# A change to a kernel

A Trainium2 kernel in raw Bass. Each change is traced through the code before it is run; then its result is given, and at the end why.

## The inputs

From the reference program:

~~~python
D_MODEL = 1024
BATCH = 1
SEQ = 256
DEPTH = 1
NSA_HEADS = 8
NSA_KV_GROUPS = 2
NSA_HPG = NSA_HEADS // NSA_KV_GROUPS
NSA_HEAD_DIM = 64
CMP_LEN = 32
CMP_STRIDE = 16
CMP_HIDDEN = 256
SEL_BLOCK = 64
SEL_TOP_N = 16
N_LOCAL_SEL = 2
WINDOW = 512
Q_BLOCK = 128
RET_HEADS = 4
RET_QK_DIM = 128
RET_V_DIM = 256
RET_CHUNK = 128
ROPE_BASE = 10000.0
REL_BUCKETS = 32
REL_MAX_DIST = 128
N_GROUPS = 4
EXPERTS_PER_GROUP = 8
N_EXPERTS = N_GROUPS * EXPERTS_PER_GROUP
EXPERT_TOP_K = 2
EXPERT_FF = 256
EPS = 1e-6
NSA_Q_W = NSA_HEADS * NSA_HEAD_DIM
NSA_KV_W = NSA_KV_GROUPS * NSA_HEAD_DIM
RET_QK_W = RET_HEADS * RET_QK_DIM
RET_V_W = RET_HEADS * RET_V_DIM
SPLITS = (NSA_Q_W, 6 * NSA_KV_W, 3 * NSA_HEADS, RET_QK_W, RET_QK_W, RET_V_W, RET_V_W, D_MODEL, D_MODEL)
IN_PROJ_W = NSA_Q_W + 6 * NSA_KV_W + 3 * NSA_HEADS + 2 * RET_QK_W + 2 * RET_V_W + 2 * D_MODEL
kernel_name = 'hybrid_nsa_retention_hmoe_block'
_drawn_inputs = setup_inputs
def setup_inputs(seed: int = 0) -> dict:
    key = jax.random.key(seed)
    ks = jax.random.split(key, 24)
    f32 = jnp.float32
    def nrm(k, shape, scale):
        return jax.random.normal(k, shape, f32) * scale
    D = D_MODEL
    return {
        'x': nrm(ks[0], (BATCH, SEQ, D), 1.0),
        'rel_bias': nrm(ks[1], (REL_BUCKETS, NSA_HEADS), 0.5),
        'norm_mix': 1.0 + nrm(ks[2], (DEPTH, D), 0.01),
        'w_in': nrm(ks[3], (DEPTH, D, IN_PROJ_W), D ** -0.5),
        'cmp_pos_k': nrm(ks[4], (DEPTH, CMP_LEN, NSA_HEAD_DIM), 0.1),
        'cmp_k_w1': nrm(ks[5], (DEPTH, CMP_LEN * NSA_HEAD_DIM, CMP_HIDDEN), (CMP_LEN * NSA_HEAD_DIM) ** -0.5),
        'cmp_k_w2': nrm(ks[6], (DEPTH, CMP_HIDDEN, NSA_HEAD_DIM), CMP_HIDDEN ** -0.5),
        'cmp_pos_v': nrm(ks[7], (DEPTH, CMP_LEN, NSA_HEAD_DIM), 0.1),
        'cmp_v_w1': nrm(ks[8], (DEPTH, CMP_LEN * NSA_HEAD_DIM, CMP_HIDDEN), (CMP_LEN * NSA_HEAD_DIM) ** -0.5),
        'cmp_v_w2': nrm(ks[9], (DEPTH, CMP_HIDDEN, NSA_HEAD_DIM), CMP_HIDDEN ** -0.5),
        'ret_norm': 1.0 + nrm(ks[10], (DEPTH, RET_V_W), 0.01),
        'w_nsa_up': nrm(ks[11], (DEPTH, NSA_Q_W, D), NSA_Q_W ** -0.5),
        'w_ret_up': nrm(ks[12], (DEPTH, RET_V_W, D), RET_V_W ** -0.5),
        'w_out': nrm(ks[13], (DEPTH, D, D), D ** -0.5),
        'norm_ffn': 1.0 + nrm(ks[14], (DEPTH, D), 0.01),
        'w_router_group': nrm(ks[15], (DEPTH, D, N_GROUPS), D ** -0.5),
        'b_router_group': nrm(ks[16], (DEPTH, N_GROUPS), 0.01),
        'w_router_expert': nrm(ks[17], (DEPTH, D, N_EXPERTS), D ** -0.5),
        'b_router_expert': nrm(ks[18], (DEPTH, N_EXPERTS), 0.01),
        'moe_w_gate': nrm(ks[19], (DEPTH, N_EXPERTS, D, EXPERT_FF), D ** -0.5),
        'moe_w_up': nrm(ks[20], (DEPTH, N_EXPERTS, D, EXPERT_FF), D ** -0.5),
        'moe_w_down': nrm(ks[21], (DEPTH, N_EXPERTS, EXPERT_FF, D), EXPERT_FF ** -0.5),
        'norm_final': 1.0 + nrm(ks[22], (D,), 0.01),
    }
def setup_inputs(seed=0):
    import zlib
    import numpy as np
    out = dict(_drawn_inputs(seed))
    spreads = {}
    factors = {'norm_mix': 3.205,
     'cmp_pos_k': 23.311,
     'ret_norm': 37.26,
     'b_router_group': 40.152,
     'b_router_expert': 32.336,
     'norm_final': 180.055,
     'cmp_pos_v': 63.527,
     'norm_ffn': 8.0}
    for name, (base, spread) in spreads.items():
        noise = np.random.default_rng([zlib.crc32(name.encode()), seed]).standard_normal(out[name].shape)
        drawn = base * np.exp(spread * noise) if base else spread * noise
        out[name] = jnp.asarray(drawn.astype(out[name].dtype))
    for name, factor in factors.items():
        out[name] = (out[name] * factor).astype(out[name].dtype)
    return out
~~~

## The kernel

This version passes the check below. Parts that the changes do not touch are left out, as marked.

~~~python
from contextlib import ExitStack
import numpy as np
import concourse.bass as bass
from concourse import mybir
F32 = mybir.dt.float32
U32 = mybir.dt.uint32
ALU = mybir.AluOpType
ACT = mybir.ActivationFunctionType
AX = mybir.AxisListType.X
P = 128
D, S = 1024, 256
KT = D // P
TT = S // P
HEADS, GROUPS, HD = 8, 2, 64
PAIRS = HEADS // 2
CMP_LEN, CMP_STRIDE, CMP_HID = 32, 16, 256
# ... lines 17 to 19 left out
RH, RQ, RV = 4, 128, 256
# ... lines 21 to 27 left out
NVEC = 3 * KT + CMP_LEN
# ... lines 29 to 31 left out
NSLOT = 4
PARTS0 = 4
# ... lines 34 to 40 left out
def shape_tables():
# ... lines 42 to 47 left out
    ident = np.eye(P, dtype=np.float32)
# ... lines 49 to 53 left out
    rot = np.stack([np.concatenate([cos, cos], 1), np.concatenate([-sin, sin], 1)], 1)
    rot = rot.reshape(TT, P, 2, RQ).transpose(1, 0, 2, 3).reshape(P, -1)
# ... lines 56 to 60 left out
    mc = (t[:, None] - (np.arange(NC16) * CMP_STRIDE + CMP_LEN - 1)[None, :] >= 0).astype(np.float32)
    mc = mc.reshape(TT, P, NC16).transpose(1, 0, 2).reshape(P, -1)
    hm = (np.arange(P)[:, None] // NC16 == np.arange(HEADS)[None, :]).astype(np.float32)
    io = np.broadcast_to(np.arange(NE, dtype=np.float32), (P, NE))
    tri = (np.arange(P)[:, None] < np.arange(P)[None, :]).astype(np.float32)
    fold = np.tile(np.eye(C, dtype=np.float32), (P // C, 1))
    packed = np.concatenate([ident, ident[::-1], mc, hm, io, rot, dec, tri, fold], 1)
    return dict(buckets=buckets, packed=np.ascontiguousarray(packed))
C_ID, C_J = 0, P
C_MC = 2 * P
C_HM = C_MC + TT * NC16
C_IO = C_HM + HEADS
C_ROT = C_IO + NE
C_DEC = C_ROT + TT * 2 * RQ
# ... lines 75 to 84 stand in the diff
        + ["gr10", "gr11", "PT4.0", "PT4.1", "PT5.0", "PT5.1", "rTq0", "rTq1", "rTk0", "rTk1", "PV2"]
        + ["PT6.0", "PT6.1", "PT7.0", "PT7.1", "ga0", "PV3", "ST0", "ST1", "ST2", "ST3", "ga1", "ga2", "ga3"]
        + ["Y00", "Y01", "gb0", "Y10", "Y11", "gb1", "gb2"]
        + [f"yrT{i}" for i in range(4)] + ["gb3"] + [f"up{i}" for i in range(8)])
END_JOBS = [("out0", 4), ("out1", 5), ("out2", 6), ("x2T00", 0), ("x2T01", 1), ("route0", 3), ("out3", 7),
# ... lines 90 to 92 left out
SEG = dict(first=GATHER_N, body=BATCH_C + GATHER_N + DOWN_C, last=BATCH_C + DOWN_C)
SEG_BANK0 = dict(first=len(BATCH_C) % 4, body=0, last=0)
SEG_N = {s: [sum((i + SEG_BANK0[s]) % 4 == b for i in range(len(js))) for b in range(4)] for s, js in SEG.items()}
ROUND_N = [SEG_N["first"][b] + (NB - 1) * SEG_N["body"][b] + SEG_N["last"][b] for b in range(4)]
NBANK = 8
PLACE = {j: (i % NBANK, i // NBANK) for i, j in enumerate(JOBS)}
LAST_N = [len(range(b, len(JOBS), NBANK)) for b in range(NBANK)]
for _job, _b in END_JOBS:
    PLACE[_job] = (_b, LAST_N[_b])
    LAST_N[_b] += 1
LAST_USE = dict(kv0="vs", kv1="vwg", q="qT1", qr="qr1", kr="kr1", w1k="hpk", w1v="hpv", vr0="vr01", vr1="vr11",
                gr0="gr01", gr1="gr11", ga0="ga1", ga1="ga3", gb0="gb1", gb1="gb3",
                upn="up7", upr0="up7", upr1="up7", out0="out3", out1="out3")
def build(nc, a, out):
    with ExitStack() as ctx:
        def sb(name, shape, dt=F32):
            return ctx.enter_context(nc.sbuf_tensor(name, shape, dt))
        def sem(name):
            return ctx.enter_context(nc.semaphore(name))
        bank = [ctx.enter_context(nc.psum_tensor(f"bank{i}", [P, 512], F32)) for i in range(NBANK)]
        full = [sem(f"full{i}") for i in range(NBANK)]
        emptied = [sem(f"emptied{i}") for i in range(NBANK)]
        def ps(job):
            return bank[PLACE[job][0]]
        def is_full(job):
            b, n = PLACE[job]
            return full[b], n + 1
        def is_emptied(job):
            b, n = PLACE[job]
            return emptied[b], n + 1
        ring = sb("ring", [P, NSLOT * SLOT])
        x = sb("x", [P, TT, D])
        xs = sb("xs", [P, TT, D])
        def region(name, n=2048):
            return sb(name, [P, n])
# ... lines 128 to 130 left out
        hT = pair_a[:, 0:2048].rearrange("p (k t) -> p k t", k=KT)
        y = pair_a[:, 2048:4096].rearrange("p (t d) -> p t d", t=TT)
        vr = pair_b[:, 0:2048].rearrange("p (t d) -> p t d", t=TT)
        gr = pair_b[:, 2048:4096].rearrange("p (t d) -> p t d", t=TT)
# ... lines 135 to 141 stand in the diff
        q_and_ya = region("queries_and_attention")
        qT = q_and_ya[:, 0:1024].rearrange("p (a t) -> p a t", a=PAIRS)
        yaT = q_and_ya[:, 1024:2048].rearrange("p (a t) -> p a t", a=PAIRS)
        Kpad = r_kpad
        attention = region("attention_small")
        take_at = [0]
        def small(*shape):
            n = int(np.prod(shape))
# ... lines 150 to 152 left out
            return v.rearrange(f"p ({' '.join(names)}) -> p {' '.join(names)}", **dict(zip(names, shape)))
# ... lines 154 to 169 left out
        st = sb("st", [P, 256])
# ... lines 171 to 178 left out
        ones = sb("ones", [P, P])
        posm = sb("posm", [P, TT, NE])
        zeros = sb("zeros", [P, P])
# ... lines 182 to 187 left out
        rtmp = yaT[:, 0:2, :].rearrange("p a t -> p (a t)")
        bdram = nc.dram_tensor("bias_rows", (HEADS, 384), F32, kind="Internal").ap()
        ident = cst[:, C_ID:C_ID + P]
# ... lines 191 to 196 left out
        rot = cst[:, C_ROT:C_ROT + TT * 2 * RQ].rearrange("p (t s d) -> p t s d", t=TT, s=2)
        decay = cst[:, C_DEC:C_DEC + RH * S].rearrange("p (h i) -> p h i", h=RH)
        Tt = Tb[:, :].rearrange("p (h j) -> p h j", h=HEADS)
        yrT = Tb[:, :].rearrange("p (k t) -> p k t", k=KT)
        Kp = Kpad[:, :].rearrange("p (g s n) -> p g s n", g=GROUPS, s=2)
        STs = Kpad[:, 0:RH * 384].rearrange("p (h n) -> p h n", h=RH)
        prob = nsa[:, 0:3072].rearrange("p (h b n) -> p h b n", h=4, b=2)
        PT = nsa[:, 3072:6144].rearrange("p (h b n) -> p h b n", h=4, b=2)
        gate = nsa[:, 0:2 * KT * S].rearrange("p (w k t) -> p w k t", w=2, k=KT)
# ... lines 206 to 209 left out
        hg = m0[:, 768:1792].rearrange("p (k s) -> p k s", k=KT)
        gu_sb = m0[:, 1792:2816].rearrange("p (b n) -> p b n", b=2)
        o_sb = m0[:, 2816:3840].rearrange("p (h n) -> p h n", h=2)
        m1 = cst[:, C_ROT + D:C_ROT + D + 512].rearrange("p (a j f s) -> p a j f s", a=2, j=BE, f=2)
# ... lines 214 to 224 stand in the diff
        s_brow, s_out = sem("bias_rows_stored"), sem("out_stored")
# ... lines 226 to 232 stand in the diff
        s_Xb = sem("cmp_blocks_ready")
        s_cm, s_ce, s_pc = sem("cmp_max"), sem("cmp_exp"), sem("cmp_prob_ready")
        s_sg, s_gt = sem("branch_gates_tanh"), sem("swish_tanh")
        s_y = sem("ret_y_ready")
        s_mrg = sem("merged_ready")
        s_rm, s_re = sem("router_args"), sem("router_exps")
        s_gu = [sem(f"gate_up_loaded{j}") for j in range(BE)]
        s_dw = [[sem(f"down_half{h}_loaded{j}") for h in range(2)] for j in range(BE)]
        s_gu_res = [sem(f"resident_gate_up_loaded{j}") for j in range(NRES)]
        s_dw_res = [sem(f"resident_down_loaded{j}") for j in range(BE)]
        s_out1, s_out0_used = sem("out1_loaded"), sem("out0_used")
        s_sq, s_xn, s_xr, s_w = sem("squares_summed"), sem("x_normed"), sem("expert_input_done"), sem("selection_weights_ready")
        s_wr = sem("router_weights_scaled")
        s_nffn, s_nr = sem("ffn_norm_loaded"), sem("rounds_ready")
        s_sel, s_tanh = sem("selection_ready"), sem("expert_tanh")
        s_shift = sem("slots_shifted")
        s_hch = sem("expert_vector_chain")
        s_M, s_seed, s_sum, s_fsq = sem("membership_ready"), sem("sums_seeded"), sem("sums_complete"), sem("final_squares")
        s_fin, s_fq, s_flast = sem("final_ready"), sem("last_quarter_scaled"), sem("last_quarter_ready")
        def slot(block):
            if block == "out1":
                return pair_b[:, :]
            i = BLOCKS.index(block)
            return ring[:, (i % NSLOT) * SLOT:(i % NSLOT + 1) * SLOT]
        def loaded(block):
            if block == "out1":
                return s_out1, 16
            i = BLOCKS.index(block)
            return s_slot[i % NSLOT], 16 * (i // NSLOT + 1) + (16 * (PARTS0 - 1) if i % NSLOT == 0 else 0)
        def cols(block, n):
            return slot(block)[:, 0:KT * n].rearrange("p (k n) -> p k n", k=KT)
        w_in = a["w_in"][0].rearrange("(k p) n -> p k n", p=P)
        SRC = {
            "kv0": (w_in[:, :, 512:1024], 512), "kv1": (w_in[:, :, 1024:1304], 280), "q": (w_in[:, :, 0:512], 512),
            "qr": (w_in[:, :, 1304:1816], 512), "kr": (w_in[:, :, 1816:2328], 512),
            "vr0": (w_in[:, :, 2328:2840], 512), "vr1": (w_in[:, :, 2840:3352], 512),
            "gr0": (w_in[:, :, 3352:3864], 512), "gr1": (w_in[:, :, 3864:4376], 512),
            "ga0": (w_in[:, :, 4376:4888], 512), "ga1": (w_in[:, :, 4888:5400], 512),
            "gb0": (w_in[:, :, 5400:5912], 512), "gb1": (w_in[:, :, 5912:6424], 512),
        }
        for nm, src in (("w1k", "cmp_k_w1"), ("w1v", "cmp_v_w1")):
            SRC[nm] = (a[src][0].rearrange("(k p) n -> p k n", p=P), None)
        SRC["upn"] = (a["w_nsa_up"][0].rearrange("(k p) n -> p k n", p=P), None)
        for i in range(2):
            SRC[f"upr{i}"] = (a["w_ret_up"][0].rearrange("(k p) n -> p k n", p=P)[:, 4 * i:4 * i + 4, :], None)
            SRC[f"out{i}"] = (a["w_out"][0].rearrange("(k p) n -> p k n", p=P)[:, 4 * i:4 * i + 4, :], None)
# ... lines 279 to 284 left out
        def place(seg, job, r, b=0):
# ... lines 286 to 296 left out
        def step_out(*at):
            k, n = place(*at)
            return emptied[k], n + 1
# ... lines 300 to 303 left out
            with eng.If(left > 1):
                with eng.Fori(1, ROUNDS) as r:
                    with eng.If(r < left):
                        body(r)
# ... lines 308 to 316 stand in the diff
                    sp.wait_ge(*is_full(LAST_USE[BLOCKS[bi - NSLOT]]))
                src, n = SRC[b]
                dst = cols(b, n) if n else slot(b).rearrange("p (k n) -> p k n", k=src.shape[1])
# ... lines 320 to 326 stand in the diff
            load(3)
            sp.wait_ge(*is_emptied("btab"))
            sp.dma_start(bdram, etab[:, :]).then_inc(s_brow, 16)
            sp.wait_ge(s_brow, 16)
            for h in range(HEADS):
                src = bass.AP(bdram.tensor, h * 384, [[1, P], [1, S]])
                sp.dma_start(U[:, h * S:(h + 1) * S], src).then_inc(s_U[h], 16)
# ... lines 334 to 338 left out
            def load_gu(j, e):
                for w, v in enumerate((gate_v, up_v)):
                    sp.dma_start(GU[j][:, :, w, :], expert(v, j, e)).then_inc(s_gu[j], 16)
            def load_dw(js, e):
                for h in range(2):
                    for j in js:
                        cs = slice(h * 512, (h + 1) * 512)
                        sp.dma_start(DW[j][:, :, cs], expert(down_v[:, :, :, cs], j, e)).then_inc(s_dw[j][h], 16)
            def load_dw_res(j):
                sp.dma_start(DW_res[j], down_v[BE + j]).then_inc(s_dw_res[j], 16)
# ... lines 349 to 351 left out
            sp.wait_ge(*is_full("Y11"))
            load_dw((2, 3), 0)
            load_dw_res(0)
            sp.wait_ge(*is_full("PV3"))
            load_dw_res(3)
            load(BLOCKS.index("out0"))
            sp.wait_ge(s_y, TT)
            sp.dma_start(slot("out1").rearrange("p (k n) -> p k n", k=4), SRC["out1"][0]).then_inc(s_out1, 16)
            def vec(dst, src, s):
                sp.dma_start(dst, src.rearrange("(a n) -> a n", a=1).broadcast_to((P, D))).then_inc(s, 16)
            sp.wait_ge(*is_full("yrT3"))
            load_gu(0, 0)
            sp.wait_ge(*is_full("up7"))
# ... lines 365 to 368 left out
            for j in range(NRES):
                if j == 0:
                    sp.wait_ge(s_out0_used, 1)
                else:
                    sp.wait_ge(*is_full("out3"))
                for w, v in enumerate((gate_v, up_v)):
                    sp.dma_start(GU_res[j][:, :, w, :], v[BE + j]).then_inc(s_gu_res[j], 16)
            sp.wait_ge(s_seed, 1)
            sp.wait_ge(s_xn, TT)
            load_dw_res(1)
            sp.wait_ge(s_xr, TT)
            load_dw_res(2)
            def one_round(r):
                if not isinstance(r, int):
                    sp.wait_ge(*step_full("last", "O1.c", r - 1))
# ... lines 384 to 386 left out
                def behind(b, job):
                    sp.wait_ge(*step_full("body", job, r, b))
# ... lines 389 to 406 left out
            rounds(sp, one_round)
            for t in range(TT):
                for n in range(2):
                    if 2 * t + n < 3:
                        sp.wait_ge(s_fin, 2 * t + n + 1)
                    else:
                        sp.wait_ge(s_flast, 1)
                    sp.dma_start(out[0, t * P:(t + 1) * P, n * 512:(n + 1) * 512], xe[:, t, n * 512:(n + 1) * 512]).then_inc(s_out, 16)
            sp.wait_ge(s_out, 64)
# ... lines 416 to 421 stand in the diff
                pool.tensor_tensor(st[:, col + 32:col + 34], st[:, col:col + 2],
                                   st[:, 250:251].broadcast_to((P, 2)), ALU.pow).then_inc(s_rstd, 1)
            pool.memset(relb[:, :], 1.0).then_inc(s_relone, 1)
            rstd(1, 0)
            pool.memset(Kpad[:, :], 0.0)
            pool.memset(X[:, :, :, :], 0.0)
            pool.memset(Xb[:, :, :, :, :], 0.0)
# ... lines 429 to 436 stand in the diff
            pool.dma_start(wr[:, :, NG:NG + NE], a["w_router_expert"][0].rearrange("(k p) g -> p k g", p=P)).then_inc(s_rw, 16)
# ... lines 438 to 444 stand in the diff
                    for hi in range(2):
                        ins = pool.tensor_tensor(Xb[:, i, 8 * hi:8 * hi + 8, g, 0:NCMP], win[:, :, hi:hi + NCMP, 0],
                                                 vecT[:, 24 + 16 * i + 8 * hi:32 + 16 * i + 8 * hi].unsqueeze(2).broadcast_to((P, 8, NCMP)), ALU.add)
            ins.then_inc(s_Xb, 1)
            k = [0]
            def link(ins):
                k[0] += 1
                ins.then_inc(s_plg, 1)
                pool.wait_ge(s_plg, k[0])
            pool.wait_ge(*is_emptied("hidk"))
            pool.wait_ge(*is_emptied("hidv"))
            link(pool.tensor_tensor(hid2[:, :], hid[:, :], hid[:, :], ALU.mult))
            link(pool.tensor_scalar(hid2[:, :], hid2[:, :], 0.044715, 1.0, ALU.mult, ALU.add))
# ... lines 458 to 461 left out
            for n in range(2):
                for g in range(GROUPS):
                    c0 = 64 + n * 32 + g * 16
# ... lines 465 to 469 left out
            for t in range(TT):
                pool.wait_ge(s_rs, 6 + t)
                pool.tensor_tensor(st[:, 36 + t:37 + t], st[:, 4 + t:5 + t], st[:, 250:251], ALU.pow).then_inc(s_rstd, 1)
# ... lines 473 to 476 left out
            for t in range(TT):
                pool.wait_ge(s_rs, 8 + t)
                pool.tensor_tensor(st[:, 38 + t:39 + t], st[:, 6 + t:7 + t], st[:, 250:251], ALU.pow).then_inc(s_rstd, 1)
# ... lines 480 to 483 left out
        def _(pe):
            def begin(job):
                b, n = PLACE[job]
                if n > 0:
                    pe.wait_ge(emptied[b], n)
                return bank[b]
            def done(job, ins):
                ins.then_inc(full[PLACE[job][0]], 1)
            def have(*jobs):
                for j in jobs:
                    pe.wait_ge(*is_emptied(j))
            def mm(o, l, r, s, e):
                return nc.tensor.matmul(o, l, r, start=s, stop=e)
            def features(job, block, c0s, n=512):
                o = begin(job)
                pe.wait_ge(*loaded(block))
                for i, c0 in enumerate(c0s):
# ... lines 501 to 512 stand in the diff
                o = begin(job)
                for i, s in enumerate(srcs):
                    ins = nc.tensor.transpose(o[:, i * P:(i + 1) * P], s, ident)
                done(job, ins)
            def scores(t, h):
                j = f"S{t}.{h}"
                o = begin(j)
                w = (t + 1) * P
                for b in range(2):
                    ins = mm(o[:, b * S:b * S + w], qT[:, h // 2, t * P:(t + 1) * P],
                             Kp[:, h // 4, h % 2, b * S:b * S + w], True, True)
                done(j, ins)
# ... lines 525 to 528 left out
            def attend(pr):
                j = f"PV{pr}"
                have(*[f"PT{2 * pr + i}.{b}" for i in range(2) for b in range(2)])
                o = begin(j)
                g = pr // 2
                heads = [(2 * pr + i, o[i * HD:(i + 1) * HD, :]) for i in range(2)]
                for b, v in ((0, vsel), (1, vwin)):
                    for h, oo in heads:
                        mm(oo[:, 0:S], v[:, 0, g * HD:(g + 1) * HD], PT[:, h % 4, b, 0:S], b == 0, False)
                    for h, oo in heads:
                        mm(oo[:, P:S], v[:, 1, g * HD:(g + 1) * HD], PT[:, h % 4, b, S:384], False, False)
# ... lines 540 to 556 stand in the diff
            features("kwT", "kv1", (0,), 280)
            tokens("vwg", "kv1", (0, 1), 128, 152, 280)
            features("qT0", "q", (0, 128))
            features("qT1", "q", (256, 384))
            for i in range(HEADS):
                pe.wait_ge(s_U[i], 16)
# ... lines 563 to 570 stand in the diff
                scores(1, h)
            tokens("kr0", "kr", (0,), 0, 512)
            tokens("kr1", "kr", (1,), 0, 512)
            for h in range(2, 4):
                scores(0, h)
                scores(1, h)
            def compress_hidden(i, block):
                j = "hp" + "kv"[i]
                o = begin(j)
                pe.wait_ge(*loaded(block))
                w = slot(block).rearrange("p (l n) -> p l n", l=16)
# ... lines 582 to 596 left out
            pe.wait_ge(s_cst2, 16)
# ... lines 598 to 640 left out
            for s, nm in enumerate("qk"):
                for t in range(TT):
                    pe.wait_ge(*is_emptied(f"{nm}r{t}"))
# ... lines 644 to 731 left out
            for b in range(4, NBANK):
                pe.wait_ge(emptied[b], LAST_N[b])
            def add(q, l, r, s, e, w=512):
# ... lines 735 to 748 left out
            def steps(seg, r, b, weights):
                def start(job):
                    k, n = place(seg, job, r, b)
                    pe.wait_ge(emptied[k], n)
# ... lines 753 to 848 left out
            for q in range(4):
                ins = add(q, zeros[:, :], zeros[:, 0:1], False, True, 1)
            ins.then_inc(s_sum, 1)
        @block.scalar
        def _(act):
            def take(job):
                act.wait_ge(*is_full(job))
# ... lines 856 to 883 stand in the diff
            copy("vs", vsel[:, :, :], o[:, 0:2 * P].rearrange("p (t d) -> p t d", t=TT))
            o = take("vwg")
            copy("vwg", vwin[:, :, :], o[:, 0:304].rearrange("p (t d) -> p t d", t=TT))
            act.wait_ge(*is_emptied("vwg"))
            nc.scalar.activation(sg[:, :, :], vwin[:, :, P:P + 24], ACT.Tanh, scale=0.5).then_inc(s_sg, 1)
            for i in range(2):
                o = take(f"qT{i}")
                copy(f"qT{i}", qT[:, 2 * i:2 * i + 2, :], o[:, :].rearrange("p (a t) -> p a t", a=2), HD ** -0.5)
            for i in range(4):
                o = take(f"U{i}")
                copy(f"U{i}", Tb[:, i * 512:(i + 1) * 512], o[:, :])
# ... lines 895 to 902 left out
            def probs_out(h):
                for b in range(2):
                    o = take(f"PT{h}.{b}")
                    if h >= 4:
                        act.wait_ge(*is_full(f"PV{(h - 4) // 2}"))
                    copy(f"PT{h}.{b}", PT[:, h % 4, b, :], o[:, 0:384])
            def swish(t, n):
                o = take(f"gr{n}{t}")
                nc.scalar.activation(gr[:, t, n * 512:(n + 1) * 512], o[:, :], ACT.Tanh, scale=0.5).then_inc(s_gt, 1)
# ... lines 912 to 931 left out
            nc.scalar.activation(hid2[:, :], hid2[:, :], ACT.Tanh, scale=0.7978845608028654).then_inc(s_th, 1)
# ... lines 933 to 936 left out
            act.wait_ge(s_ms, 2)
            for g in range(GROUPS):
                for r in range(2):
                    nc.scalar.activation(Kc[r * HD:(r + 1) * HD, g, r, :], o[r * HD:(r + 1) * HD, g * 16:(g + 1) * 16],
                                         ACT.Copy, scale=0.5).then_inc(s_ac, 1)
# ... lines 942 to 974 left out
            act.wait_ge(*is_full("PV3"))
# ... lines 976 to 982 left out
            def squares(t, n):
                act.wait_ge(*is_emptied(f"out{2 * t + n}"))
                nc.scalar.activation(xe[:, t, n * 512:(n + 1) * 512], x[:, t, n * 512:(n + 1) * 512], ACT.Square,
                                     accum_out=st[:, 204 + 2 * t + n:205 + 2 * t + n]).then_inc(s_sq, 1)
            def normed(t):
                act.wait_ge(s_rstd, 6 + t)
                nc.scalar.activation(xe[:, t, :], x[:, t, :], ACT.Copy, scale=st[:, 36 + t:37 + t]).then_inc(s_xn, 1)
# ... lines 990 to 1007 left out
            def steps(seg, r, b):
                def out_of(job, dst, src=slice(0, 512)):
                    k, _ = place(seg, job, r, b)
                    act.wait_ge(*step_full(seg, job, r, b))
                    nc.scalar.activation(dst, bank[k][:, src], ACT.Copy).then_inc(emptied[k], 1)
                def gathered():
                    out_of("G0.n", hg[:, 0:4, :].rearrange("p k s -> p (k s)"))
                def tanh(j):
                    job = f"T{j}.c"
                    act.wait_ge(*step_full(seg, job, r, b))
                    nc.scalar.activation(th_sb[:, j, :, :].rearrange("p f s -> p (f s)"), bank[place(seg, job, r, b)[0]][:, 0:2 * C],
                                         ACT.Tanh, scale=0.5).then_inc(s_tanh, 1)
# ... lines 1020 to 1041 left out
            for q in range(3):
                nc.scalar.activation(m0[:, 512 * (q + 1):512 * (q + 2)], bank[4 + q][:, :], ACT.Square,
                                     accum_out=st[:, 210 + q:211 + q]).then_inc(s_fsq, 1)
            act.wait_ge(s_rstd, 9)
            nc.scalar.activation(xe[:, 1, 512:D], bank[7][:, :], ACT.Copy, scale=st[:, 39:40]).then_inc(s_fq, 1)
        @block.vector
        def _(dve):
            chain = [0]
            def link(ins):
                chain[0] += 1
                ins.then_inc(s_dv, 1)
                dve.wait_ge(s_dv, chain[0])
            V = nc.vector
            def take(job):
                dve.wait_ge(*is_full(job))
                return ps(job)
            def freed(job, ins):
# ... lines 1059 to 1082 stand in the diff
                for g in range(GROUPS):
                    src = o[g * HD:(g + 1) * HD, :].rearrange("p (v t) -> p v t", v=2)[:, :, par:S]
                    ins = V.tensor_copy(X[par * HD:(par + 1) * HD, :, g, 0:S - par], src)
            freed("kvcT", ins)
            for job, n0 in (("ksT", 0), ("kwT", S)):
                o = take(job)
                for par in range(2):
                    for g in range(GROUPS):
                        ins = V.tensor_copy(Kp[par * HD:(par + 1) * HD, g, par, n0:n0 + S], o[g * HD:(g + 1) * HD, 0:S])
# ... lines 1092 to 1108 stand in the diff
                        dve.wait_ge(*is_emptied(f"U{i}"))
                if h >= 4:
                    dve.wait_ge(*is_full(f"PT{h - 4}.1"))
                for t in range(TT):
                    j = f"S{t}.{h}"
                    o = take(j)
                    w = (t + 1) * P
                    for b in range(2):
                        dst = prob[:, h % 4, b, 0:P] if t == 0 else prob[:, h % 4, b, P:384]
                        ins = V.tensor_tensor_reduce(dst, o[:, b * S:b * S + w], Tt[:, h, S - w:S], 1.0, -3e38, ALU.add, ALU.max,
                                                     mx[:, t, h, b:b + 1])
                    freed(j, ins)
                for t in range(TT):
                    dve.wait_ge(*is_emptied(f"S{t}.{h}"))
                tsc(mneg[:, :, h, :], mx[:, :, h, :], -1.0, None, ALU.mult, ALU.bypass).then_inc(s_neg, 1)
            def scaled(h):
                dve.wait_ge(s_exp, h + 1)
                link(V.reciprocal(coef[:, :, h, :], sums[:, :, h, :]))
                link(V.tensor_tensor(coef[:, :, h, :], coef[:, :, h, :],
                                     sg[:, :, :].rearrange("p t (b h) -> p t b h", b=3)[:, :, 1:3, h], ALU.mult))
                for b in range(2):
                    for t in range(TT):
# ... lines 1131 to 1139 stand in the diff
            rotate("k", 1, 1)
            scaled(0)
            scaled(1)
            biased(2)
# ... lines 1144 to 1148 left out
            freed("cmpkv", V.scalar_tensor_tensor(Vc[:, :, :], o[:, 64:128].unsqueeze(1).broadcast_to((P, HEADS, HD)), 0.5,
                                                  headmask.unsqueeze(2).broadcast_to((P, HEADS, HD)), ALU.mult, ALU.mult))
# ... lines 1151 to 1163 left out
            dve.wait_ge(*is_emptied("Sc"))
# ... lines 1165 to 1197 left out
            for i, (t, hp) in enumerate(((0, 0), (0, 1), (1, 0), (1, 1))):
# ... lines 1199 to 1205 left out
                tsc(st[:, 8 + 4 * i:10 + 4 * i], st[:, 120:124].rearrange("p (a b) -> p b a", b=2)[:, 1, :], EPS, None,
                    ALU.add, ALU.bypass).then_inc(s_rs, 1)
                dve.wait_ge(s_rstd, 2 + i)
                if i == 0:
                    for q in range(4):
                        dve.wait_ge(*is_full(f"U{q}"))
# ... lines 1212 to 1215 left out
                if hp == 1:
                    for q in range(2):
                        dve.wait_ge(*is_emptied(f"Y{t}{q}"))
                    if t == 0:
                        for q in ("gr00", "gr01", "gr10", "gr11"):
                            dve.wait_ge(*is_emptied(q))
                    V.tensor_tensor(y[:, t, :], y[:, t, :], gr[:, t, :], ALU.mult).then_inc(s_y, 1)
# ... lines 1223 to 1228 left out
            for i in range(KT):
                o = take(f"up{i}")
                if i % 2 == 0:
                    for w in "ab":
                        dve.wait_ge(*is_emptied(f"g{w}{i // 2}"))
                V.scalar_tensor_tensor(gate[:, 0, i, :], gate[:, 0, i, :], 1.0, o[:, 0:S], ALU.add, ALU.mult)
                freed(f"up{i}", V.scalar_tensor_tensor(gate[:, 1, i, :], gate[:, 1, i, :], 1.0, o[:, S:2 * S], ALU.add, ALU.mult))
                dve.wait_ge(*is_emptied(f"up{i}"))
                V.tensor_tensor(gate[:, 0, i, :], gate[:, 0, i, :], gate[:, 1, i, :], ALU.add).then_inc(s_mrg, 1)
            dve.wait_ge(s_rw, 64)
            V.tensor_tensor(wr[:, :, :], wr[:, :, :], vecT[:, KT:2 * KT].unsqueeze(2).broadcast_to((P, KT, NG + NE)), ALU.mult).then_inc(s_wr, 1)
# ... lines 1240 to 1243 left out
            def variance(t):
                dve.wait_ge(s_sq, 2 * t + 2)
                link(V.tensor_tensor(st[:, 200 + t:201 + t], st[:, 204 + 2 * t:205 + 2 * t], st[:, 205 + 2 * t:206 + 2 * t], ALU.add))
                tsc(st[:, 4 + t:5 + t], st[:, 200 + t:201 + t], 1.0 / D, EPS, ALU.mult, ALU.add).then_inc(s_rs, 1)
# ... lines 1248 to 1250 left out
            def router(t):
# ... lines 1252 to 1259 left out
                tsc(rt[:, t, 108:109], rt[:, t, 48:49], -1.0, None, ALU.mult, ALU.bypass).then_inc(s_rm, 1)
# ... lines 1261 to 1263 left out
                dve.wait_ge(*is_emptied(f"route{t}"))
# ... lines 1265 to 1271 left out
                V.tensor_tensor(comb1[:, t, :], comb1[:, t, :], rt[:, t, 124:156], ALU.add).then_inc(s_M, 1)
# ... lines 1273 to 1277 left out
            dve.wait_ge(s_ms, 2)
# ... lines 1279 to 1287 left out
            V.tensor_tensor(posm[:, :, :], o[:, 0:2 * NE].rearrange("p (t e) -> p t e", t=TT),
                            posm[:, :, :], ALU.add).then_inc(emptied[PLACE["pos"][0]], 1)
            dve.wait_ge(*is_emptied("pos"))
# ... lines 1291 to 1306 left out
            def steps(seg, r, b):
                n = r * NB + b
                def out_of(job, dst, src=slice(0, 512)):
                    k, _ = place(seg, job, r, b if seg == "body" else 0)
                    dve.wait_ge(*step_full(seg, job, r, b if seg == "body" else 0))
                    V.tensor_copy(dst, bank[k][:, src]).then_inc(emptied[k], 1)
                def gathered():
                    out_of("G1.n", hg[:, 4:8, :].rearrange("p k s -> p (k s)"))
                def hidden(j):
# ... lines 1316 to 1318 left out
                    V.scalar_tensor_tensor(h, t, 1.0, bank[k][:, 0:2 * C], ALU.add, ALU.mult).then_inc(s_hch, 1)
                    dve.wait_ge(s_hch, n * BE + j + 1)
                    V.tensor_tensor(h, h, bank[k][:, 2 * C:4 * C], ALU.mult).then_inc(emptied[k], 1)
# ... lines 1322 to 1332 left out
                if seg == "first":
                    if not isinstance(r, int):
                        V.tensor_scalar(posm[:, :, :], posm[:, :, :], -float(C), None, ALU.add, ALU.bypass).then_inc(s_shift, 1)
# ... lines 1336 to 1365 left out
            link(V.tensor_tensor_reduce(m0[:, 2560:3072], m0[:, 2048:2560], m0[:, 2048:2560], 1.0, 0.0, ALU.mult, ALU.add, st[:, 213:214]))
            for t in range(TT):
                dve.wait_ge(s_fsq, 2 + t)
                link(V.tensor_tensor(st[:, 202 + t:203 + t], st[:, 210 + 2 * t:211 + 2 * t], st[:, 211 + 2 * t:212 + 2 * t], ALU.add))
                tsc(st[:, 6 + t:7 + t], st[:, 202 + t:203 + t], 1.0 / D, EPS, ALU.mult, ALU.add).then_inc(s_rs, 1)
            dve.wait_ge(s_nf, 16)
            for q in range(3):
# ... lines 1373 to 1387 stand in the diff
        aps[name] = nc.dram_tensor(f"in_{name}", v.shape, mybir.dt.from_np(v.dtype), kind="ExternalInput").ap()
    out = nc.dram_tensor("out_0", (1, S, D), F32, kind="ExternalOutput").ap()
    build(nc, aps, out)
    r = run_bass_kernel_spmd(nc, [arrays], core_ids=[0])
    return r.results[0]["out_0"]
~~~

## The check

Each version is built for the chip and then run in the instruction-level simulator with its race detector on. The run must end, and the outputs must be finite and agree with the reference within bounds. A version can fail by a data race, a semaphore race, a deadlock, NaN or inf, wrong values, a read of memory that it has not written, or a refusal by the build. The simulator fills memory that was never written with NaN and refuses most reads of bytes that still belong to an earlier tile.

## Change 1, to the kernel above

~~~diff
--- before.py
+++ after.py
@@ -75,10 +75,10 @@
 C_TRI = C_DEC + RH * S
 C_FOLD = C_TRI + P
 C_END = C_FOLD + C
-BLOCKS = ["kv0", "kv1", "q", "qr", "kr", "w1k", "vr0", "w1v", "vr1", "gr0", "gr1",
+BLOCKS = ["qr", "kv0", "kv1", "q", "kr", "w1k", "vr0", "w1v", "vr1", "gr0", "gr1",
           "ga0", "ga1", "gb0", "gb1", "upn", "upr0", "upr1", "out0"]
-JOBS = (["vecT"] + [f"xT{i}" for i in range(4)]
-        + ["btab", "kvcT", "ksT", "vs", "kwT", "vwg", "qT0", "qT1", "U0", "U1", "U2", "U3", "qr0", "qr1"]
+JOBS = (["qr0", "R", "qr1", "btab"]
+        + ["kvcT", "ksT", "vs", "kwT", "vwg", "qT0", "qT1", "U0", "U1", "U2", "U3"]
         + ["S0.0", "S1.0", "S0.1", "S1.1", "kr0", "kr1", "S0.2", "S1.2", "S0.3", "S1.3", "hpk", "vr00", "hidk", "vr01", "hpv"]
         + ["PT0.0", "PT0.1", "hidv", "PT1.0", "PT1.1", "vr10", "vr11", "cmpkv", "PT2.0", "PT2.1", "PT3.0", "PT3.1"]
         + ["S0.4", "S1.4", "S0.5", "S1.5", "Sc", "gr00", "gr01", "PcT", "S0.6", "S1.6", "S0.7", "S1.7", "PV0", "PV1"]
@@ -135,7 +135,6 @@
         cst = sb("cst", [P, C_END])
         buckets = sb("buckets", [BUCKETS + 1, S + P])
         relb = sb("relb", [BUCKETS + 1, HEADS])
-        vecs = sb("vecs", [NVEC, P])
         vecT = sb("vecT_sb", [P, NVEC])
         etab = sb("etab", [HEADS, 384])
         Tb = sb("Tb", [P, HEADS * S])
@@ -214,11 +213,15 @@
         hide, th_sb = m1[:, 0], m1[:, 1]
         h2T = nsa[:, 2048:4096].rearrange("p (k t) -> p k t", k=KT)
         xe = Tb[:, :].rearrange("p (t d) -> p t d", t=TT)
+        xw = Tb[:, :].rearrange("p (k t) -> p k t", k=KT)
+        diag = vr[:, 0, 0:TT * P]
         U = y[:, :, :].rearrange("p t d -> p (t d)")
         qkr = xs[:, :, :].rearrange("p t (s d) -> p t s d", s=2)
         s_cst, s_cst2, s_relone, s_vec, s_tab, s_small, s_rw, s_nf = (sem(n) for n in
             ("transposers_loaded", "cst_loaded", "bias_row_of_ones", "vecs_loaded", "tables_loaded", "small_loaded", "router_loaded", "nf_loaded"))
         s_x = [sem(f"x_loaded{t}") for t in range(TT)]
+        s_xT = [sem(f"xT_loaded{i}") for i in range(2)]
+        s_xw, s_diag, s_ones, s_h = sem("x_weighted"), sem("rstd_diagonal"), sem("ones_ready"), sem("h_ready")
         s_plg = sem("pool_gelu_chain")
         s_slot = [sem(f"slot_loaded{i}") for i in range(NSLOT)]
         s_U = [sem(f"bias_rows_loaded{h}") for h in range(HEADS)]
@@ -226,7 +229,6 @@
         s_ms = sem("memsets_done")
         s_dv = sem("vector_chain")
         s_ac = sem("scalar_chain")
-        s_xs = sem("xs_ready")
         s_rs, s_rstd = sem("variance_ready"), sem("rstd_ready")
         s_neg, s_exp, s_prob = sem("negmax_ready"), sem("exp_done"), sem("prob_ready")
         s_garg, s_th, s_hid = sem("gelu_arg"), sem("gelu_tanh"), sem("hidden_ready")
@@ -308,9 +310,6 @@
         block = ctx.enter_context(nc.Block())
         @block.sync
         def _(sp):
-            for t in range(TT):
-                sp.dma_start(x[:, t, :], a["x"][0, t * P:(t + 1) * P, :]).then_inc(s_x[t], 16)
-            sp.dma_start(cst[:, 0:C_MC], a["packed"][:, 0:C_MC]).then_inc(s_cst, 16)
             def load(bi):
                 b = BLOCKS[bi]
                 if bi >= NSLOT:
@@ -320,7 +319,12 @@
                 sp.dma_start(dst, src).then_inc(loaded(b)[0], 16)
             for i in range(PARTS0):
                 ks = slice(i * KT // PARTS0, (i + 1) * KT // PARTS0)
-                sp.dma_start(cols("kv0", 512)[:, ks, :], SRC["kv0"][0][:, ks, :]).then_inc(s_slot[0], 16)
+                if i < 2:
+                    sp.dma_start(xw[:, 4 * i:4 * i + 4, :], a["xT"][:, 4 * i:4 * i + 4, :]).then_inc(s_xT[i], 16)
+                sp.dma_start(cols("qr", 512)[:, ks, :], SRC["qr"][0][:, ks, :]).then_inc(s_slot[0], 16)
+            for t in range(TT):
+                sp.dma_start(x[:, t, :], a["x"][0, t * P:(t + 1) * P, :]).then_inc(s_x[t], 16)
+            sp.dma_start(cst[:, 0:C_MC], a["packed"][:, 0:C_MC]).then_inc(s_cst, 16)
             load(1)
             sp.dma_start(cst[:, C_MC:C_END], a["packed"][:, C_MC:C_END]).then_inc(s_cst2, 16)
             load(2)
@@ -416,6 +420,7 @@
         @block.gpsimd
         def _(pool):
             pool.memset(st[:, 250:251], -0.5).then_inc(s_ms, 1)
+            pool.memset(ones[:, :], 1.0).then_inc(s_ones, 1)
             pool.wait_ge(s_ms, 1)
             def rstd(n, col):
                 pool.wait_ge(s_rs, n)
@@ -429,8 +434,7 @@
             pool.memset(Kc[:, :, :, :], 0.0)
             pool.memset(rt[:, :, :], -3e38)
             pool.memset(Pc[:, :, :, :], NEG)
-            pool.memset(zeros[:, :], 0.0)
-            pool.memset(ones[:, :], 1.0).then_inc(s_ms, 1)
+            pool.memset(zeros[:, :], 0.0).then_inc(s_ms, 1)
             for i, nm in enumerate(("cmp_k_w2", "cmp_v_w2")):
                 pool.dma_start(w2[:, i, :, :], a[nm][0].rearrange("(k p) d -> p k d", p=P)).then_inc(s_small, 16)
             pool.dma_start(wr[:, :, 0:NG], a["w_router_group"][0].rearrange("(k p) g -> p k g", p=P)).then_inc(s_rw, 16)
@@ -438,7 +442,7 @@
             pool.dma_start(rbias[:, 0:NG], a["b_router_group"].broadcast_to((P, NG))).then_inc(s_rw, 16)
             pool.dma_start(rbias[:, NG:NG + NE], a["b_router_expert"].broadcast_to((P, NE))).then_inc(s_rw, 16)
             pool.wait_ge(*is_emptied("kvcT"))
-            pool.wait_ge(*is_emptied("vecT"))
+            pool.wait_ge(s_vec, 16)
             for i in range(2):
                 for g in range(GROUPS):
                     win = X[:, i, g, :].rearrange("p (c u two) -> p u c two", u=8, two=2)
@@ -501,12 +505,12 @@
                     for k in range(KT):
                         ins = mm(o[:, i * S:(i + 1) * S], cols(block, n)[:, k, c0:c0 + P], hT[:, k, :], k == 0, k == KT - 1)
                 done(job, ins)
-            def tokens(job, block, ts, c0, w, n=512):
+            def tokens(job, block, ts, c0, w, n=512, h=hT):
                 o = begin(job)
                 pe.wait_ge(*loaded(block))
                 for i, t in enumerate(ts):
                     for k in range(KT):
-                        ins = mm(o[:, i * w:(i + 1) * w], hT[:, k, t * P:(t + 1) * P], cols(block, n)[:, k, c0:c0 + w],
+                        ins = mm(o[:, i * w:(i + 1) * w], h[:, k, t * P:(t + 1) * P], cols(block, n)[:, k, c0:c0 + w],
                                  k == 0, k == KT - 1)
                 done(job, ins)
             def transposes(job, srcs):
@@ -540,17 +544,24 @@
                 for h, oo in heads:
                     ins = mm(oo[:, 0:S], Vc[:, h, :], PcT[:, :], False, True)
                 done(j, ins)
-            o = begin("vecT")
-            pe.wait_ge(s_cst, 16)
-            pe.wait_ge(s_vec, 80)
-            done("vecT", nc.tensor.transpose(o[:, 0:NVEC], vecs[:, :], ident[0:NVEC, 0:NVEC]))
-            pe.wait_ge(s_xs, TT)
-            for i in range(4):
-                transposes(f"xT{i}", [xs[:, t, k * P:(k + 1) * P] for k in (2 * i, 2 * i + 1) for t in range(TT)])
+            o = begin("qr0")
+            for k in range(KT):
+                if k % 2 == 0:
+                    pe.wait_ge(s_slot[0], 16 * (k // 2 + 1))
+                pe.wait_ge(s_xw, k + 1)
+                ins = mm(o[:, :], xw[:, k, 0:P], cols("qr", 512)[:, k, :], k == 0, k == KT - 1)
+            done("qr0", ins)
+            o = begin("R")
+            pe.wait_ge(s_ones, 1)
+            for t in range(TT):
+                pe.wait_ge(s_diag, t + 1)
+                ins = mm(o[:, t * P:(t + 1) * P], ones[:, :], diag[:, t * P:(t + 1) * P], True, True)
+            done("R", ins)
+            tokens("qr1", "qr", (1,), 0, 512, h=xw)
             pe.wait_ge(s_tab, 32)
             o = begin("btab")
             done("btab", mm(o[0:HEADS, 0:384], relb[:, :], buckets[:, :], True, True))
-            have(*[f"xT{i}" for i in range(4)])
+            pe.wait_ge(s_h, 4)
             features("kvcT", "kv0", (0, 128))
             features("ksT", "kv0", (256,))
             tokens("vs", "kv0", (0, 1), 384, 128)
@@ -563,8 +574,6 @@
             for i in range(4):
                 o = begin(f"U{i}")
                 done(f"U{i}", mm(o[:, :], flip, U[:, i * 512:(i + 1) * 512], True, True))
-            tokens("qr0", "qr", (0,), 0, 512)
-            tokens("qr1", "qr", (1,), 0, 512)
             have("qT0", "qT1", "ksT", "kwT")
             for h in range(2):
                 scores(0, h)
@@ -856,28 +865,12 @@
                 return ps(job)
             def freed(job, ins):
                 ins.then_inc(emptied[PLACE[job][0]], 1)
-            def norm_cols(pre, i, c0):
-                o = take(f"{pre}{i}")
-                act.wait_ge(*is_emptied("vecT"))
-                for j in range(2):
-                    k = 2 * i + j
-                    ins = nc.scalar.activation(hT[:, k, :], o[:, j * S:(j + 1) * S], ACT.Copy, scale=vecT[:, c0 + k:c0 + k + 1])
-                freed(f"{pre}{i}", ins)
             def copy(job, dst, src, scale=1.0):
                 freed(job, nc.scalar.activation(dst, src, ACT.Copy, scale=scale))
-            act.dma_start(vecs[0:8, :], a["norm_mix"][0].rearrange("(k p) -> k p", p=P)).then_inc(s_vec, 16)
-            act.dma_start(vecs[8:16, :], a["norm_ffn"][0].rearrange("(k p) -> k p", p=P)).then_inc(s_vec, 16)
-            act.dma_start(vecs[16:24, :], a["ret_norm"][0].rearrange("(k p) -> k p", p=P)).then_inc(s_vec, 16)
-            for i, nm in enumerate(("cmp_pos_k", "cmp_pos_v")):
-                act.dma_start(vecs[24 + 16 * i:40 + 16 * i, :],
-                              a[nm][0].rearrange("(l two) d -> l (two d)", two=2)).then_inc(s_vec, 16)
+            act.dma_start(vecT[:, :], a["vec_cols"]).then_inc(s_vec, 16)
             act.dma_start(buckets[:, :], a["buckets"]).then_inc(s_tab, 16)
             act.wait_ge(s_relone, 1)
             act.dma_start(relb[0:BUCKETS, :], a["rel_bias"]).then_inc(s_tab, 16)
-            o = take("vecT")
-            copy("vecT", vecT[:, :], o[:, 0:NVEC])
-            norm_cols("xT", 1, 0)
-            norm_cols("xT", 3, 0)
             o = take("btab")
             copy("btab", etab[:, :], o[0:HEADS, 0:384])
             o = take("vs")
@@ -1059,24 +1052,48 @@
                 ins.then_inc(emptied[PLACE[job][0]], 1)
             def tsc(o, i, s1, s2, op0, op1):
                 return V.tensor_scalar(o, i, s1, s2, op0, op1)
-            def norm_cols(pre, i, c0):
-                o = take(f"{pre}{i}")
-                dve.wait_ge(*is_emptied("vecT"))
-                for j in range(2):
-                    k = 2 * i + j
-                    ins = tsc(hT[:, k, :], o[:, j * S:(j + 1) * S], vecT[:, c0 + k:c0 + k + 1], None, ALU.mult, ALU.bypass)
-                freed(f"{pre}{i}", ins)
+            dve.wait_ge(s_vec, 16)
+            for k in range(KT):
+                if k % 4 == 0:
+                    dve.wait_ge(s_xT[k // 4], 16)
+                tsc(xw[:, k, :], xw[:, k, :], vecT[:, k:k + 1], None, ALU.mult, ALU.bypass).then_inc(s_xw, 1)
             for t in range(TT):
                 dve.wait_ge(s_x[t], 16)
-                ins = V.tensor_tensor_reduce(xs[:, t, :], x[:, t, :], x[:, t, :], 1.0, 0.0, ALU.mult, ALU.add,
+                ins = V.tensor_tensor_reduce(gr[:, t, :], x[:, t, :], x[:, t, :], 1.0, 0.0, ALU.mult, ALU.add,
                                              st[:, 200 + t:201 + t])
             link(ins)
             tsc(st[:, 0:2], st[:, 200:202], 1.0 / D, EPS, ALU.mult, ALU.add).then_inc(s_rs, 1)
             dve.wait_ge(s_rstd, 1)
+            dve.wait_ge(s_cst, 16)
             for t in range(TT):
-                tsc(xs[:, t, :], x[:, t, :], st[:, 32 + t:33 + t], None, ALU.mult, ALU.bypass).then_inc(s_xs, 1)
-            norm_cols("xT", 0, 0)
-            norm_cols("xT", 2, 0)
+                tsc(diag[:, t * P:(t + 1) * P], ident, st[:, 32 + t:33 + t], None, ALU.mult, ALU.bypass).then_inc(s_diag, 1)
+            o = take("R")
+            dve.wait_ge(s_xw, KT)
+            for i in range(4):
+                ins = V.tensor_tensor(hT[:, 2 * i:2 * i + 2, :], xw[:, 2 * i:2 * i + 2, :],
+                                      o[:, 0:S].unsqueeze(1).broadcast_to((P, 2, S)), ALU.mult)
+                ins.then_inc(s_h, 1)
+            dve.wait_ge(s_h, 4)
+            V.tensor_copy(st[:, 252:253], o[:, 0:1]).then_inc(emptied[PLACE["R"][0]], 1)
+            def rotate(nm, s, t):
+                o = take(f"{nm}r{t}")
+                ov = o[:, :].rearrange("p (h d) -> p h d", h=RH)
+                q = qkr[:, t, s, :].rearrange("p (h d) -> p h d", h=RH)
+                tmp = rtmp.rearrange("p (h d) -> p h d", h=RH)
+                parts = ((q, ov, rot[:, t, 0:1, :].broadcast_to((P, RH, RQ))),
+                         (tmp[:, :, 0:64], ov[:, :, 64:128], rot[:, t, 1:2, 0:64].broadcast_to((P, RH, 64))),
+                         (tmp[:, :, 64:128], ov[:, :, 0:64], rot[:, t, 1:2, 64:128].broadcast_to((P, RH, 64))))
+                for dst, src, turned in parts:
+                    if nm == "q":
+                        ins = V.scalar_tensor_tensor(dst, src, st[:, 32 + t:33 + t], turned, ALU.mult, ALU.mult)
+                    else:
+                        ins = V.tensor_tensor(dst, src, turned, ALU.mult)
+                link(ins)
+                freed(f"{nm}r{t}", V.tensor_tensor(q, q, tmp, ALU.add))
+                dve.wait_ge(*is_emptied(f"{nm}r{t}"))
+            dve.wait_ge(s_cst2, 16)
+            rotate("q", 0, 0)
+            rotate("q", 0, 1)
             o = take("kvcT")
             dve.wait_ge(s_ms, 2)
             for par in range(2):
@@ -1092,17 +1109,6 @@
                 freed(job, ins)
             dve.wait_ge(s_sg, 1)
             link(tsc(sg[:, :, :], sg[:, :, :], 1.0, 0.5, ALU.add, ALU.mult))
-            dve.wait_ge(*is_full("xT3"))
-            def rotate(nm, s, t):
-                o = take(f"{nm}r{t}")
-                ov = o[:, :].rearrange("p (h d) -> p h d", h=RH)
-                q = qkr[:, t, s, :].rearrange("p (h d) -> p h d", h=RH)
-                tmp = rtmp.rearrange("p (h d) -> p h d", h=RH)
-                V.tensor_tensor(q, ov, rot[:, t, 0:1, :].broadcast_to((P, RH, RQ)), ALU.mult)
-                V.tensor_tensor(tmp[:, :, 0:64], ov[:, :, 64:128], rot[:, t, 1:2, 0:64].broadcast_to((P, RH, 64)), ALU.mult)
-                link(V.tensor_tensor(tmp[:, :, 64:128], ov[:, :, 0:64], rot[:, t, 1:2, 64:128].broadcast_to((P, RH, 64)), ALU.mult))
-                freed(f"{nm}r{t}", V.tensor_tensor(q, q, tmp, ALU.add))
-                dve.wait_ge(*is_emptied(f"{nm}r{t}"))
             def biased(h):
                 if h == 0:
                     for i in range(4):
@@ -1131,9 +1137,6 @@
                         p = prob[:, h % 4, b, 0:P] if t == 0 else prob[:, h % 4, b, P:384]
                         ins = tsc(p, p, coef[:, t, h, b:b + 1], None, ALU.mult, ALU.bypass)
                 ins.then_inc(s_prob, 1)
-            dve.wait_ge(s_cst2, 16)
-            rotate("q", 0, 0)
-            rotate("q", 0, 1)
             biased(0)
             biased(1)
             rotate("k", 1, 0)
@@ -1373,15 +1376,19 @@
                 t, w = q // 2, slice((q % 2) * 512, (q % 2 + 1) * 512)
                 dve.wait_ge(s_rstd, 8 + t)
                 V.scalar_tensor_tensor(xe[:, t, w], bank[4 + q][:, :], st[:, 38 + t:39 + t], nf[:, w], ALU.mult, ALU.mult).then_inc(s_fin, 1)
-_INS = ["x", "rel_bias", "norm_mix", "w_in", "cmp_pos_k", "cmp_k_w1", "cmp_k_w2", "cmp_pos_v", "cmp_v_w1", "cmp_v_w2",
-        "ret_norm", "w_nsa_up", "w_ret_up", "w_out", "norm_ffn", "w_router_group", "b_router_group",
+_INS = ["x", "rel_bias", "w_in", "cmp_k_w1", "cmp_k_w2", "cmp_v_w1", "cmp_v_w2", "w_nsa_up", "w_ret_up", "w_out", "norm_ffn", "w_router_group", "b_router_group",
         "w_router_expert", "b_router_expert", "moe_w_gate", "moe_w_up", "moe_w_down", "norm_final"]
+def columns(x, norm_mix, norm_ffn, ret_norm, pos_k, pos_v):
+    xT = x[0].reshape(S, KT, P).transpose(2, 1, 0)
+    rows = [np.asarray(v)[0].reshape(-1, P) for v in (norm_mix, norm_ffn, ret_norm, pos_k, pos_v)]
+    return dict(xT=xT, vec_cols=np.concatenate(rows, 0).T)
 def kernel(**inputs):
     import concourse.bacc as bacc
     from concourse.bass_utils import run_bass_kernel_spmd
     nc = bacc.Bacc("TRN2", target_bir_lowering=False, num_devices=1)
     arrays, aps = {}, {}
     tables = shape_tables()
+    tables.update(columns(*(inputs[n] for n in ("x", "norm_mix", "norm_ffn", "ret_norm", "cmp_pos_k", "cmp_pos_v"))))
     for name in _INS + list(tables):
         v = np.ascontiguousarray(inputs[name] if name in inputs else tables[name])
         arrays[f"in_{name}"] = v
~~~

### Trace

1. Hunks in order.
- BLOCKS/JOBS: `qr` becomes block 0 (ring slot 0). JOBS starts `qr0, R, qr1, btab`. `vecT`, `xT0..3` and the later `qr0, qr1` go.
- Buffers: `vecs` goes. `xw` is a view of `Tb`, `diag` a view of `vr[:, 0, 0:256]`.
- Semaphores: `s_xT[2]`, `s_xw`, `s_diag`, `s_ones`, `s_h` come; `s_xs` goes.
- SP: xT halves interleave with four `qr` parts on `s_slot[0]`; x and the first cst part follow.
- Pool: the `ones` memset moves early with `s_ones`; `zeros` carries the second `s_ms`; Pool waits `s_vec`.
- PE: `tokens` gains `h=`; new `qr0` loop, `R`, `qr1`; wait `s_h`.
- ACT: one DMA fills `vecT`; `norm_cols` goes.
- DVE: weights `xw`, squares into `gr`, builds `diag`, makes `hT`, and `rotate("q")` moves earlier with an rstd scalar.
- Host: new arrays `xT` and `vec_cols`.

2. Job order. PE issues qr0, R, qr1, btab, kvcT, ksT, vs, kwT, vwg, qT0, qT1, U0..U3, S0.0, which is the JOBS order. Banks are qr0=0, R=1, qr1=2, btab=3, kvcT=4, ksT=5, vs=6, kwT=7, vwg=0. `vwg` waits `emptied[0] >= 1`, met when rotate("q",0,0) frees qr0. qT0 (bank 1) waits on R's release by the `st[:, 252:253]` copy, and qT1 (bank 2) on qr1's release. Each has exactly one release, so the counts agree.

3. Block slots. BLOCKS is qr(0), kv0(1), kv1(2), q(3), kr(4, slot 0). `load(4)` waits `is_full("qr1")`, the last reader of qr. `loaded("qr")` is 16 + 48 = 64 and `loaded("kr")` is 32 + 48 = 80. kv0 is slot 1 with one DMA and target 16; `load(1)`, `load(2)`, `load(3)` now cover kv0, kv1, q. The slot map is consistent.

4. Does PE know which `qr` part has landed? SP issues, with no wait between parts:
`sp.dma_start(cols("qr", 512)[:, ks, :], ...).then_inc(s_slot[0], 16)` for i = 0..3, ks = 0:2, 2:4, 4:6, 6:8.
PE runs `pe.wait_ge(s_slot[0], 16 * (k // 2 + 1))` at even k, then `mm(..., cols("qr", 512)[:, k, :], ...)`.
- k=0: waits 16 and reads part 0.
- k=2: waits 32 and reads part 1.
- k=4: waits 48 and reads part 2.
- k=6: waits 64 and reads part 3.
All four DMAs feed one counter and may be in flight together. Each destination has 128 partitions, so the transfer spreads over 16 engines, each posting its own +1. The Trainium skill's "DMA: Bandwidth & Descriptors" says that completion is not FIFO per issuing engine, that an intermediate value does not identify landed bytes, and that two DMAs in flight on one semaphore can fill each other's count. Thus 16 can be, for example, 15 engines of part 0 plus one of part 1. The matmul at k=0 would then read columns still being written.
Only 64 is unambiguous, since the total posted before `load(4)` is 4 × 16. `load(4)` cannot add early, because it waits on qr1 full.

5. Does anything else order the parts? PE's other wait in the loop is `pe.wait_ge(s_xw, k + 1)`. That depends on `s_xT[k // 4]` and `s_vec`, which are separate DMAs. The xT halves have a semaphore each; the qr parts do not. `s_xT[1]` comes from a DMA issued before qr part 1, so even its completion says nothing about qr part 0. In the old code kv0's four parts were consumed only through `loaded("kv0")` = 64 in `features` and `tokens`, so 16, 32 and 48 were never waited on. This ambiguity is new and nothing closes it.

6. Is xw safe? DVE waits `s_xT[0]` at k=0 and `s_xT[1]` at k=4, 16 each with one DMA each. It scales in place and increments `s_xw` to 8. PE waits k+1 for `qr0`, so `qr1` follows the wait at 8. ACT later overwrites `Tb` in `copy(f"U{i}", Tb[...])` after `is_full("U0")`. PE reached U0 after qr1 and after `s_h >= 4`, so both PE and DVE reads of `xw` precede it.

7. Is `R` right? `ones.T @ diag` with diag[k, n] = ident[k, n]·rstd[k] gives rstd[n] on every partition. `diag` is written after `s_cst` and `s_rstd`; PE waits `s_diag` 1 and 2 and `s_ones`. The 256 output columns fit one bank. `hT` multiplies SBUF `xw` by one PSUM operand, which VectorE may do; four increments reach `s_h` = 4. The one-element copy comes after that wait and releases bank 1.

8. Removed PE `s_cst` wait: do `flip` and `ident` remain ordered? DVE waits `s_cst` before `s_diag`, and PE waits `s_diag`, so the DMA reaches PE transitively.

9. Query scaling. `qr0` holds xw·W for tokens on partitions, without rstd. `rotate` multiplies each of its three products by `st[:, 32 + t:33 + t]`, and the final add keeps the factor, so q carries rstd once. k uses `hT`, which already has it, and takes the plain branch. `rot` is covered by `s_cst2`. `xs` now has no earlier use in the printed lines, so dropping `is_full("xT3")` leaves no reader behind.

10. Scratch. The square output in `gr` finishes before `link(ins)` returns. ACT writes `gr` only after gr00 is full, far behind PE's `s_h` wait. `diag` is last read by R; its overwriting as vr comes after vr00, later on PE.

11. Vectors and memsets. `vec_cols` is 8+8+8+16+16 = 56 rows transposed to [128, 56], matching NVEC = 24 + 32. DVE and Pool both wait `s_vec >= 16`, one DMA. `s_ms` still totals 2, with its second increment on the last printed memset.

12. Could the program stall? qr0 needs only DMAs and `s_xw`; R needs DVE, which needs Pool's rstd after `s_rs` 1; rotate("q",0,1) needs qr1, issued on PE without waiting for `s_h`. SP blocks first at btab emptied, after issuing every load these steps need. No cycle appears.

13. Weighing. Buffer views, counts, arithmetic and progress hold in the printed lines. The fault is in steps 4 and 5: waits at 16, 32 and 48 on `s_slot[0]` that increments of different in-flight DMAs can meet. It is structural on every schedule and comes at the first matmul. The possible stale read of the ring is its consequence, so a semaphore race is forecast ahead of a data race. The remaining doubt is whether the detector treats transfers of one queue as ordered.

Verdict before the run: it fails with a semaphore race (chance of passing: 14 in 100).

### Result

The version failed with a semaphore race.

~~~text
SemaphoreRace: PE (I-502) waits for semaphore $133 slot_loaded0 >= 16, which can be met by SP (I-53) (incremented it to 16) and also by SP (I-57) (incremented it to 64): on hardware the wait may pass after either.
~~~

## Trying a fix

Step 4 found it: PE's first wait, `slot_loaded0 >= 16`, can be met by the part at SP I-53 or helped by the one at I-57, the increment to 64. Each `qr` part needs its own semaphore; waiting once for 64 would lose the overlap.

~~~diff
--- before.py
+++ after.py
@@ -225,4 +225,5 @@
         s_plg = sem("pool_gelu_chain")
         s_slot = [sem(f"slot_loaded{i}") for i in range(NSLOT)]
+        s_part = [sem(f"qr_part_loaded{i}") for i in range(PARTS0 - 1)] + [s_slot[0]]
         s_U = [sem(f"bias_rows_loaded{h}") for h in range(HEADS)]
         s_brow, s_out = sem("bias_rows_stored"), sem("out_stored")
@@ -261,5 +262,5 @@
                 return s_out1, 16
             i = BLOCKS.index(block)
-            return s_slot[i % NSLOT], 16 * (i // NSLOT + 1) + (16 * (PARTS0 - 1) if i % NSLOT == 0 else 0)
+            return s_slot[i % NSLOT], 16 * (i // NSLOT + 1)
         def cols(block, n):
             return slot(block)[:, 0:KT * n].rearrange("p (k n) -> p k n", k=KT)
@@ -322,5 +323,5 @@
                 if i < 2:
                     sp.dma_start(xw[:, 4 * i:4 * i + 4, :], a["xT"][:, 4 * i:4 * i + 4, :]).then_inc(s_xT[i], 16)
-                sp.dma_start(cols("qr", 512)[:, ks, :], SRC["qr"][0][:, ks, :]).then_inc(s_slot[0], 16)
+                sp.dma_start(cols("qr", 512)[:, ks, :], SRC["qr"][0][:, ks, :]).then_inc(s_part[i], 16)
             for t in range(TT):
                 sp.dma_start(x[:, t, :], a["x"][0, t * P:(t + 1) * P, :]).then_inc(s_x[t], 16)
@@ -548,5 +549,5 @@
             for k in range(KT):
                 if k % 2 == 0:
-                    pe.wait_ge(s_slot[0], 16 * (k // 2 + 1))
+                    pe.wait_ge(s_part[k // 2], 16)
                 pe.wait_ge(s_xw, k + 1)
                 ins = mm(o[:, :], xw[:, k, 0:P], cols("qr", 512)[:, k, :], k == 0, k == KT - 1)
~~~

Each part now has a full count of 16 that no other in-flight transfer can meet. The last part stays on `s_slot[0]`, so `qr` needs 16 there and `kr` 32; `load(4)` still follows `qr1`. Three semaphores are added, and a left-out line that relies on the old offset would break. The first message may also have hidden a fault in the moved rotations or views, but the printed orders hold, so a pass is likely. Chance of passing: 84 in 100.

The patched version passed the check.

The pass confirms that a semaphore per part removes the reported race and that the lowered counts in `loaded` agree; the patched version was not run on a chip. It cures the fault: 16 on each of the four waits now means that part has landed. It adds no order between the loads and keeps the part-by-part start of `qr0`. The cost is three more semaphores. `loaded("qr")` now counts the last part's increments alone; `qr1` is safe because PE has already waited for all four parts in `qr0`.

## Why change 1 failed

The rule that decides the case is in the Trainium skill's "DMA: Bandwidth & Descriptors": two DMAs in flight on one semaphore can fill each other's count, so a value below the full sum does not identify the landed part. Before the change, the printed readers of the split `kv0` waited through `loaded("kv0")` for that full sum.

A chip could be harmed too: the skill reports stale partitions seen on trn2 with a shared semaphore.

The trace in hindsight. The forecast was right, and its cause is the reported one. Step 4 decided it with its four counts; step 5 showed that the old readers waited for the full sum. One reason in step 5 is false: it infers from the `s_xT[1]` DMA being issued before `qr` part 1 that its completion says nothing about part 0. That DMA is issued after part 0, so being issued before part 1 proves nothing about part 0. Step 5's conclusion that nothing closes the ambiguity holds for another reason: at k=0 PE waits only for `s_xw >= 1`, which rests on `s_xT[0]` and `s_vec`, and the `s_xT[0]` DMA is issued before part 0. The result settles step 13's doubt: the detector does not treat these transfers of one queue as ordered. Step 10's ordering of `gr` and `vr` against their later writers, and the "printed lines" limits in steps 9 and 11, rested partly on left-out code. The patched version passed the whole check, so the first message hid no second fault that the check finds.

To carry over. When a load split into several unwaited DMAs on one semaphore starts to be consumed part by part, check every wait below the full sum: on that semaphore only the full sum identifies landed bytes, and giving each part consumed early its own semaphore, as the fix does, is a cure.
